# A change to a kernel

A Trainium2 kernel in raw Bass. Each change is traced through the code before it is run; then its result is given, and at the end why.

## The inputs

From the reference program:

~~~python
D_MODEL = 1024
BATCH = 1
SEQ = 256
DEPTH = 2
DEC_BATCH = 1
DEC_SEQ = 64
PAST_LEN = 128
CHUNK = 64
Q_BLOCK = 128
HEAD_DIM = 64
MIX_WIDTH = D_MODEL
H_MEM = 4
MEM_WIDTH = H_MEM * HEAD_DIM
SELF_WIDTH = MIX_WIDTH - MEM_WIDTH
H_A = SELF_WIDTH // (2 * HEAD_DIM)
H_B = SELF_WIDTH // HEAD_DIM
N_MEM = 256
N_BUCKETS = 32
REL_MAX_DIST = 128
D_FF = ((8 * D_MODEL // 3 + 127) // 128) * 128
N_A = DEPTH // 2
N_B = DEPTH - N_A
EPS = 1e-6
NEG_INF = -1e30
SCALE = HEAD_DIM ** -0.5
kernel_name = 'yoco_diff_fox_streaming_step'
~~~

The reference program's inputs, by name, type and shape:

~~~text
x_prompt: float32 [1, 256, 1024]
x_sample: float32 [1, 64, 1024]
mem_prompt: float32 [1, 256, 1024]
cache_a_k: float32 [1, 1, 128, 6, 2, 64]
cache_a_v: float32 [1, 1, 128, 6, 128]
cache_b_k: float32 [1, 128, 12, 64]
cache_b_v: float32 [1, 128, 12, 64]
cache_b_logf: float32 [1, 128, 12]
cache_mem_k: float32 [2, 1, 256, 4, 64]
cache_mem_v: float32 [2, 1, 256, 4, 64]
rel_table: float32 [32, 6]
g_ffn1: float32 [2, 1024]
w_ffn1_in: float32 [2, 1024, 5632]
w_ffn1_out: float32 [2, 2816, 1024]
g_attn: float32 [2, 1024]
g_ffn2: float32 [2, 1024]
w_ffn2_in: float32 [2, 1024, 5632]
w_ffn2_out: float32 [2, 2816, 1024]
w_out: float32 [2, 1024, 1024]
g_mem: float32 [2, 1024]
w_mkv: float32 [2, 1024, 512]
g_qm: float32 [2, 64]
g_km: float32 [2, 64]
w_in_a: float32 [1, 1024, 2560]
g_qa: float32 [1, 64]
g_ka: float32 [1, 64]
lam_q1: float32 [1, 64]
lam_k1: float32 [1, 64]
lam_q2: float32 [1, 64]
lam_k2: float32 [1, 64]
g_sub: float32 [1, 128]
w_in_b: float32 [1, 1024, 1024]
g_qb: float32 [1, 64]
g_kv: float32 [1024]
w_kv: float32 [1024, 1548]
b_f: float32 [12]
g_kb: float32 [64]
~~~

## The kernel

This version passes the check below. Parts that the changes do not touch are left out, as marked.

~~~python
import math
from contextlib import ExitStack
import concourse.bass as bass
import numpy as np
from concourse import mybir
F32 = mybir.dt.float32
F32R = mybir.dt.float32r
ALU = mybir.AluOpType
ACT = mybir.ActivationFunctionType
AX = mybir.AxisListType
P = 128
D = 1024
# ... lines 13 to 16 left out
R = ROWS_P + ROWS_S
HD = 64
H_A, H_B, H_MEM = 6, 12, 4
N_BUCKETS = 32
EPS = 1e-6
SCALE = HD ** -0.5
NEG = -1e30
LAM_INIT = 0.8 - 0.6 * math.exp(-0.3 * 0)
BLK = KD * 256
BLK_OUT = (KF // 2) * P
NREL = ROWS_P + P - 1
GAIN = {n: KD * i for i, n in enumerate(
    ["mem0", "mem1", "ffn1_0", "attn_0", "ffn2_0", "kv", "ffn1_1", "attn_1", "ffn2_1"])}
HGAIN = {n: 9 * KD + i for i, n in enumerate(
    ["qa", "ka", "qm0", "qm1", "km0", "km1", "qb", "kb", "sub"])}
NGAIN = 9 * KD + 9
STAGES = [("in0", 11, 44, KD), ("mkv0", 1, 4, KD), ("mkv1", 1, 4, KD), ("out0", 8, 8, 0), ("pa", 5, 20, KD), ("wo0", 2, 8, 0),
          ("in1", 11, 44, KD), ("out1", 8, 8, 0), ("kv", 3, 12, KD),
          ("in2", 11, 44, KD), ("out2", 8, 8, 0), ("pb", 2, 8, KD), ("wo1", 2, 8, 0),
          ("in3", 11, 44, KD), ("out3", 8, 8, 0)]
PAIR0, TILE0, XN0 = {}, {}, {}
_n = _t = _x = 0
for _name, _pairs, _tiles, _xs in STAGES:
    PAIR0[_name], TILE0[_name], XN0[_name] = _n, _t, _x
    _n, _t, _x = _n + _pairs, _t + _tiles, _x + _xs
NEXT = {a[0]: b[0] for a, b in zip(STAGES, STAGES[1:])}
KIND = {"mkv": BLK, "in": BLK, "out": BLK_OUT, "pa": BLK, "pb": BLK, "wo": BLK, "kv": BLK}
def block_size(stage):
    return KIND[stage.rstrip("0123456789")]
NORM = {"in0": 0, "mkv0": 1, "pa": 2, "in1": 3, "kv": 4, "pb": 5, "in3": 6}
HNORM = {"mkv0": (0, 2, 0), "mkv1": (1, 2, 2), "pa_k": (2, 6, 4), "pa_q": (3, 6, 10), "pa_m": (4, 2, 16),
         "sub": (5, 6, 18), "kv": (6, 6, 24), "pb_m": (7, 2, 30), "pb_q": (8, 6, 32)}
IN_MS = ("pa_q", "pb_m")
HEAD_FREE = {"mkv0": 0, "mkv1": 1, "pa_k": 2, "pa_q": 2, "pa_m": 3, "sub": 5, "kv": 6, "pb_m": 7, "pb_q": 7}
AUX0 = {"mkv0": 0}
AUX0["mkv1"] = AUX0["mkv0"] + 2 + 2
AUX0["pa_k"] = AUX0["mkv1"] + 2 + 2
AUX0["pa_q"] = AUX0["pa_k"] + 6
AUX0["pa_v"] = AUX0["pa_q"] + 4
AUX0["pa_q4"] = AUX0["pa_v"] + 5
AUX0["pa_m"] = AUX0["pa_q4"] + 2
AUX0["kv"] = AUX0["pa_m"] + 2
AUX0["dec"] = AUX0["kv"] + 1 + 6 + 1 + 6
AUX0["pb_m"] = AUX0["dec"] + 2
WF = KD * HD + HD
def offsets(sizes):
    at, table = 0, {}
    for name, n in sizes:
        table[name] = (at, n)
        at += n
    return table, at
EARLY_AT, EARLY = offsets([("gain", NGAIN), ("ones_d", 1), ("eps", 1), ("ident", P)])
SELECT_AT, SELECT = offsets([("selq", 14 + P), ("selo", 15 + P), ("spread", 8 * P)])
LATE_AT, LATE = offsets([("causal", 256), ("zero", 1), ("bf", H_B), ("clf", H_B)])
CHUNKED = [(0, 0, 0, 0, 64), (1, 0, 64, 128, 128), (2, 0, 192, 256, 192), (3, 1, 0, 512, 256), (4, 1, 256, 768, 192)]
SQUARE = [(0, 0, 0, 0, 128), (1, 0, 128, 128, 256), (0, 1, 0, 384, 128), (1, 1, 128, 512, 256), (2, 1, 384, 768, 192)]
SHARE = 96
def attention_units(layer):
    heads, memory = [], []
    for t in range(6):
        if layer == 0:
            heads.append(dict(kind="diff", tile=t, q=[t] * 5, segs=SQUARE,
# ... lines 79 to 94 stand in the diff
LAST = len(START) - 1
HALF_AT = {3: 0, 4: 1}
ROW_BANK = [4, 5, 2, 3, 4, 5]
STORED = {"in1": 16 * 6, "in2": 16 * 7}
UNITS = [attention_units(0), attention_units(1)]
NU = len(UNITS[0])
EW = 1024
DEC = 832
DEC_HI = 640
def encoder_kernel(nc, a):
    ctx = ExitStack()
    with ctx:
        def sb(name, shape, dt=F32, where=ctx):
            return where.enter_context(nc.sbuf_tensor(name, shape, dt))
        def sem(name):
            return ctx.enter_context(nc.semaphore(name))
        raw = [sb(f"raw{s}", [P, BLK]) for s in range(2)]
        whi = [sb(f"whi{s}", [P, BLK], F32R) for s in range(2)]
        wlo = [sb(f"wlo{s}", [P, BLK], F32R) for s in range(2)]
        x = sb("x", [P, KD, R])
        with ExitStack() as region:
            ew12 = sb("ew12", [P, 2, EW], F32, region)
            sb("between", [P, EW], F32, region)
        xhi = sb("xhi", [P, KD, R], F32R)
        xlo = sb("xlo", [P, KD, R], F32R)
        with ExitStack() as region:
            hhi = sb("hhi", [P, KF, R], F32R, region)
            hlo = sb("hlo", [P, KF, R], F32R, region)
        with ExitStack() as region:
            wfs = sb("wfs", [P, WF], F32R, region)
        with ExitStack() as region:
            sb("below", [P, 14 * R], F32, region)
            dec = sb("dec", [P, DEC], F32R, region)
        qk = sb("qk", [P, 14, R])
        vT = sb("vT", [P, 6, R])
        mixhi = sb("mixhi", [P, KD, R], F32R)
        mixlo = sb("mixlo", [P, KD, R], F32R)
        with ExitStack() as region:
            sb("beneath", [P, 8 * R], F32, region)
            memt = sb("memt", [P, KD, N_MEM], F32, region)
        sb("under", [P, 8 * R])
        bias_s = sb("bias_s", [P, H_A, 192])
        dgq = sb("dgq", [P, 2, 4, P])
        minus = sb("minus", [P, P])
        sb("above", [P, 8 * R - H_A * 192 - 9 * P])
        rt0, rt1, rt2 = sb("rt0", [P, R]), sb("rt1", [P, R]), sb("rt2", [P, R])
        with ExitStack() as region:
            turns = sb("turns", [P, DEC + DEC_HI], F32R, region)
        with ExitStack() as region:
            gate = sb("gate", [P, 2, R], F32, region)
            silu = sb("silu", [P, 2, R], F32, region)
            up = sb("up", [P, 2, R], F32, region)
            hid = sb("hid", [P, 2, R], F32, region)
            lz = sb("lz", [P, 3, H_B], F32, region)
            lt = sb("lt", [P, 6, 3, H_B], F32, region)
            sq = sb("sq", [P, 2, R], F32, region)
            wf = sb("wf", [P, WF], F32, region)
        pt = sb("pt", [P, 2, EW])
        ew0 = sb("ew0", [P, EW])
        dg = sb("dg", [P, 2, HD])
        sb("beyond", [P, 2, 4, HD])
        idd = sb("idd", [P, HD])
# ... lines 157 to 189 left out
        gsub = sb("gsub", [P, 1])
        lam = sb("lam", [P, 4])
        nb = sb("nb", [P, 2, 5])
        sm = sb("sm", [P, 2, 5])
        rc = sb("rc", [P, 2, 5])
        lf = sb("lf", [P, 3, H_B])
        lf8 = sb("lf8", [P, 4, H_B])
        lf8_hi = sb("lf8_hi", [P, 3 * H_B + P], F32R)
        lf8_lo = sb("lf8_lo", [P, 3 * H_B + P], F32R)
        zT = qk[0:H_B, 13, :]
        scratch = nc.dram_tensor("bias_scratch", [64, H_A, NREL + 1], F32, kind="Internal").ap()
        pairs = [ctx.enter_context(nc.psum_tensor(f"pair{i}", [P, 1024], F32)) for i in range(2)]
        banks = [pairs[i // 2][:, 512 * (i % 2):512 * (i % 2) + 512] for i in range(4)]
        banks += [ctx.enter_context(nc.psum_tensor(f"bank{i}", [P, 512], F32)) for i in (4, 5)]
        aux = [banks[4], banks[5]]
        OB = ctx.enter_context(nc.psum_tensor("outs", [P, 1024], F32))
        MS, HS = OB[:, 0:512], OB[:, 512:1024]
        def part(array, offsets, name):
            o, n = offsets[name]
            return array[:, o:o + n]
        ident, gain, ones_d, epsc = (part(early, EARLY_AT, n) for n in ("ident", "gain", "ones_d", "eps"))
        selq, selo, spread = (part(select, SELECT_AT, n) for n in ("selq", "selo", "spread"))
        causal, zero, bfb, clf = (part(late, LATE_AT, n) for n in ("causal", "zero", "bf", "clf"))
        def out_tile_of(t):
            return qk[:, t if t < 6 else t + 6, :]
        def tile_a(j):
            return qk[:, 6 + j, :] if j < 6 else qk[:, j - 6, :] if j < 12 else vT[:, j - 12, :] if j < 18 else qk[:, j - 6, :]
        def tile_b(j):
            return qk[:, 6 + j, :] if j < 2 else qk[:, j - 2, :]
        def pair_of(column):
            return spread[:, column * P:(column + 1) * P]
        landed = [sem(f"landed{s}") for s in range(2)]
        hi_ready = [sem(f"hi_ready{s}") for s in range(2)]
        lo_ready = [sem(f"lo_ready{s}") for s in range(2)]
        half_used = sem("half_used")
        acc_ready = sem("acc_ready")
        acc_free = sem("acc_free")
        xn_hi = sem("xn_hi")
        xn_lo = sem("xn_lo")
        sq_ready = sem("sq_ready")
        ssum_step = sem("ssum_step")
        ms_ready = sem("ms_ready")
        root = sem("root")
        r_ready = sem("r_ready")
        hsq_ready = sem("hsq_ready")
        hsq_raw = sem("hsq_raw")
        hlo_ready = sem("hlo_ready")
        hstat = sem("hstat")
        hr_ready = sem("hr_ready")
        aux_ready = sem("aux_ready")
        aux_free = sem("aux_free")
        silu_out = sem("silu_out")
        hid_ready = sem("hid_ready")
        hh_ready = sem("hh_ready")
        hl_ready = sem("hl_ready")
        s_ready = sem("s_ready")
        s_taken = sem("s_taken")
        exp_done = sem("exp_done")
        rc_ready = sem("rc_ready")
        w_ready = sem("w_ready")
        w_first = sem("w_first")
# ... lines 251 to 256 stand in the diff
        o_taken = sem("o_taken")
        mix_hi = sem("mix_hi")
        mix_lo = sem("mix_lo")
        sub_row = sem("sub_row")
        sub_scaled = sem("sub_scaled")
        sub_hi = sem("sub_hi")
        sub_lo = sem("sub_lo")
        sub_rest = sem("sub_rest")
        zeroed = sem("zeroed")
        d_turns = sem("d_turns")
        dec_hi = sem("dec_hi")
        lf_step = sem("lf_step")
        lf_act = sem("lf_act")
        lf_ready = sem("lf_ready")
        wf_hi_ready = sem("wf_hi_ready")
        wf_lo_ready = sem("wf_lo_ready")
        lam_sum = sem("lam_sum")
        lam_exp = sem("lam_exp")
        trel_ready = sem("trel_ready")
        bias_in = sem("bias_in")
        dve_chain = sem("dve_chain")
        d_mem = sem("d_mem")
        d_piece = [sem(f"d_piece{q}") for q in range(LAST)]
        d_piece1 = [sem(f"d_piece1{q}") for q in range(LAST)]
        piece1_hi = sem("piece1_hi")
        ones_there = sem("ones_there")
        d_third = sem("d_third")
        first_half = sem("first_half")
        third_hi = sem("third_hi")
        third_lo = sem("third_lo")
        piece1_lo = sem("piece1_lo")
        piece_hi = sem("piece_hi")
        wo_half = sem("wo_half")
        kv_half = sem("kv_half")
        mkv_half = sem("mkv_half")
        hs_ready = sem("hs_ready")
        hs_free = sem("hs_free")
        wo_half_lo = sem("wo_half_lo")
        piece_lo = sem("piece_lo")
        d_early = sem("d_early")
        d_x = [sem(f"d_x{q}") for q in range(LAST + 1)]
        d_const = sem("d_const")
        d_cache_a = sem("d_cache_a")
        d_cache_b = sem("d_cache_b")
        d_scratch = sem("d_scratch")
        d_bias = sem("d_bias")
        d_out = sem("d_out")
        const_loads = [(select, a["select"]), (late, a["late"]), (hot, a["hot"]), (table, a["table"]),
                       (lamv, a["lamv"])]
        CONST = 16 * len(const_loads)
        weights = {"mkv0": a["w_mkv"][0:2], "mkv1": a["w_mkv"][2:4], "pa": a["w_in_a"], "pb": a["w_in_b"],
                   "kv": a["w_kv"], "wo0": a["w_out"][0:4], "wo1": a["w_out"][4:8],
                   "in0": a["w_ffn1_in"][0:22], "in1": a["w_ffn2_in"][0:22],
                   "in2": a["w_ffn1_in"][22:44], "in3": a["w_ffn2_in"][22:44],
                   "out0": a["w_ffn1_out"][0:16], "out1": a["w_ffn2_out"][0:16],
                   "out2": a["w_ffn1_out"][16:32], "out3": a["w_ffn2_out"][16:32]}
        block = ctx.enter_context(nc.Block())
        @block.sync
        def _(sp):
            def load_pair(stage, i, n):
                size = block_size(stage)
# ... lines 318 to 402 left out
        def _(pe):
# ... lines 404 to 439 left out
            def head_broadcast(hn, f0, w, tiles=None):
                idx, s_n, _ = HNORM[hn]
# ... lines 442 to 446 left out
            def turn_slot(f, src, blocks):
                wait_aux(f)
                for v, lo, n, at in blocks:
                    last = nc.tensor.transpose(aux[f % 2][0:n, at:at + P], src[:, v, lo:lo + n], ident[:])
                last.then_inc(aux_ready, 1)
            def turn_values(f0, src, tiles, chunks):
                f = f0
                for lo, n in chunks:
                    for v0 in range(0, tiles, 4):
                        turn_slot(f, src, [(v, lo, n, (v - v0) * P) for v in range(v0, min(v0 + 4, tiles))])
# ... lines 457 to 577 left out
                        if after:
                            after(2 * i + q)
                body(0, True)
                if after:
                    for i in range(1, 4):
                        body(i, False)
                else:
                    with pe.Fori(1, 4) as i:
                        body(i, False)
            def attention(layer):
                units, u0 = UNITS[layer], NU * layer
                def scores(i):
                    if i >= len(units):
                        return
                    unit, u = units[i], u0 + i
                    pair = banks[2 * (i % 2):2 * (i % 2) + 2]
                    if unit["kind"] == "diff":
                        square_scores(unit["tile"], pair, i, u)
                        return
                    last_of = {seg[1]: n for n, seg in enumerate(unit["segs"])}
                    for n, (c, b, at, _, keys) in enumerate(unit["segs"]):
                        first = n == 0 or unit["segs"][n - 1][1] != b
                        qt = unit["q"][n]
                        fox = unit["kind"] == "fox"
                        if first and i >= 2 and not fox:
                            pe.wait_ge(s_taken, 2 * (u - 2) + b + 1)
                        if fox and n == 0:
                            pe.wait_ge(s_taken, 2 * (u - 2) + 2)
                            for bank, lo, w in ((0, 0, 384), (1, 384, 448)):
                                mm(pair[bank][:, 0:w], pair_of(unit["tile"]), dec[:, lo:lo + w], start=True, stop=False)
                        t = unit["tile"]
                        for h in range(2):
                            own = slice(HD * h, HD * h + HD)
                            q = qk[own, qt if layer else qt + 6, 64 * c:64 * c + 64]
                            if fox:
                                keyed = [(kbT[own, t, 0:keys], 0)] if c < 4 else [
                                    (ckT[own, t, :], 0), (kbT[own, t, ROWS_P:R], PAST)]
                            elif unit["kind"] == "mem":
                                keyed = [(kmT[own, layer, t - 6, :], 0)]
                            else:
                                keyed = [(cmk[own, qt - 6, :], 0)]
                            for k, to in keyed:
                                last = mm(pair[b][own, at + to:at + to + k.shape[-1]], q, k, start=not fox,
                                          stop=not fox or last_of[b] == n and to == keyed[-1][1])
                        if last_of[b] == n:
                            last.then_inc(s_ready, 1)
                def square_scores(t, pair, i, u):
                    if i >= 2:
                        pe.wait_ge(s_taken, 2 * (u - 2) + 2)
                    own = [slice(0, HD), slice(HD, P)]
                    for at, rows, keys in ((0, slice(0, P), P), (P, slice(P, 2 * P), 2 * P)):
                        for h in range(2):
                            mm(pair[h][:, at:at + keys], qk[own[h], t, rows], qk[own[h], 6 + t, 0:keys],
                               start=True, stop=True)
                    sample = slice(ROWS_P, R)
                    for b, at, keyed in ((0, 384, lambda o: ckT[o, t, 0:SHARE]), (1, 384, lambda o: ckT[o, t, SHARE:PAST]),
                                         (1, 384 + PAST - SHARE, lambda o: qk[o, 6 + t, sample])):
                        for o in own:
                            k = keyed(o)
                            last = mm(pair[b][o, at:at + k.shape[-1]], qk[o, t, sample], k, start=True, stop=True)
                        if at != 384 or b == 0:
                            last.then_inc(s_ready, 1)
# ... lines 640 to 645 stand in the diff
                            if diff:
                                pe.wait_ge(w_ready, 2 * u + 1)
                            else:
                                pe.wait_ge(w_first, u - 5)
                            if layer == 0 or i >= 3:
                                pe.wait_ge(pads_clear, 3 * layer + min(i + 1 - 3 * layer, 3))
                            pe.wait_ge(aux_free, aux_by[layer][i])
# ... lines 653 to 659 stand in the diff
                            last = mm(aux[to // 256][:, to % 256:to % 256 + HD], rows, dg[:, u % 2, :],
                                      start=True, stop=True)
                        elif diff:
                            out, qt = aux[to // 256][:, to % 256:to % 256 + P], min(n, 1)
                            mm(out, rows, dgq[:, u % 2, qt, :], start=True, stop=False)
                            if n == 0:
                                pe.wait_ge(w_ready, 2 * u + 2)
                            last = mm(out, ew[u % 3][:, 384 + at:384 + at + P], dgq[:, u % 2, 2 + qt, :],
# ... lines 668 to 679 stand in the diff
                    two = [slice(0, HD), slice(HD, P)]
                    def weights_of(lo, n, h):
                        return w[:, lo:lo + n * P].rearrange("p (c e r) -> p c e r", c=n, e=2)[:, :, h, :]
# ... lines 683 to 693 stand in the diff
                                          start=c == 0, stop=c == 1)
# ... lines 695 to 700 stand in the diff
                                          start=start, stop=stop)
                    else:
                        q = HD
                        mm(OB[:, 0:4 * q], vrow[:, 0, own], w[:, 0:4 * q], start=True, stop=False)
                        mm(OB[:, 2 * q:4 * q], vrow[:, 1, own], w[:, 4 * q:6 * q], start=False, stop=True)
                        mm(OB[:, 4 * q:5 * q], cv[:, own], w[:, 6 * q:7 * q], start=True, stop=False)
                        last = mm(OB[:, 4 * q:5 * q], vrow[:, 2, own], w[:, 7 * q:8 * q], start=False, stop=True)
                    last.then_inc(av_done, 1)
                def sub_rows(tiles):
                    for t in tiles:
                        if t == 0:
                            pe.wait_ge(hr_ready, HNORM["sub"][0] + 1)
                            pe.wait_ge(s_taken, 18)
                        if t >= 4:
                            pe.wait_ge(sub_scaled, t - 3)
                        mm(banks[ROW_BANK[t]][:, 0:R], spread[:, HD * t:HD * t + 1].broadcast_to([P, P]),
                           rs[:, 0:R], start=True, stop=True).then_inc(sub_row, 1)
                def between():
                    pe.wait_ge(pt_first, u0 + step[0] + 1)
                    pe.wait_ge(pt_second, u0 + step[0] + 1)
                step = [0]
                def run_heads_first():
                    pe.wait_ge(acc_free, TILE0["pa"] + 20)
                    scores(1)
                    for i in range(len(units)):
                        step[0] = i
                        turns_of(i)
                        scores(i + 2)
                        if i == 0:
                            between()
                            head_broadcast("pa_q", AUX0["pa_q4"] + 1, R, [5])
                        if i in (2, 3):
                            between()
                            head_broadcast("pa_m", AUX0["pa_m"] + i - 2, R, [i - 2])
                        if i == 7:
                            head_stat("sub", 5, R)
                        values(i)
                        if i == 8:
                            sub_rows(range(4))
                        if i == 0:
                            head_stat("pa_m", 0, R)
                            head_stat("pa_m", 1, R)
                        if i == 2:
                            head_stat("sub", 0, R)
                        if 2 <= i <= 5:
                            head_stat("sub", i - 1, R)
                def query_row(j):
                    pe.wait_ge(hr_ready, HNORM["pb_q"][0] + 1)
                    if j:
                        pe.wait_ge(hs_free, j)
                    mm(HS[:, 0:R], pair_of(j), rs[:, 0:R], start=True, stop=True).then_inc(hs_ready, 1)
                def run_memory_first():
                    turns_of(0)
                    pe.wait_ge(acc_free, TILE0["pb"] + 8)
                    scores(1)
                    head_stat("pb_q", 4, R)
                    head_stat("pb_q", 5, R)
                    values(0)
                    scores(2)
                    turns_of(1)
                    query_row(0)
# ... lines 762 to 849 left out
            V_CHUNKS = [(0, P), (P, P), (256, 64)]
            pe.wait_ge(ones_there, 1)
            for _ in range(15):
# ... lines 853 to 882 left out
            scores_b, attention_b, _ = attention(1)
# ... lines 884 to 922 left out
            def tail_kv(i, j):
                f = AUX0["kv"] + 1
                if i == 1 and j < 3:
                    if j == 0:
                        pe.wait_ge(acc_free, TILE0["kv"] + 12)
                    lo, n = V_CHUNKS[j]
                    turn_slot(f + 2 * j, vT, [(v, lo, n, v * P) for v in range(4)])
                    turn_slot(f + 2 * j + 1, vT, [(v, lo, n, (v - 4) * P) for v in (4, 5)])
                if i == 1 and j == 3:
                    f += 6
                    wait_aux(f)
                    for c, lo in enumerate((0, 128, 192)):
                        last = nc.tensor.transpose(aux[f % 2][:, 16 * c:16 * c + H_B], zT[:, lo:lo + P],
# ... lines 936 to 977 left out
        def _(act):
# ... lines 979 to 988 left out
            def split_half(stage, q):
                slot, half = q // 2, slice(q % 2 * BLK // 2, (q % 2 + 1) * BLK // 2)
# ... lines 991 to 993 left out
                nc.scalar.activation(whi[slot][:, half], raw[slot][:, half], ACT.Copy
# ... lines 995 to 1070 left out
                        nc.scalar.activation(hhi[:, bass.ds(2 * i + c, 1), :], hid[:, c:c + 1, :], ACT.Copy
                                             ).then_inc(hh_ready, 1)
                if after:
                    for i in range(4):
                        body(i, None)
                        after(i)
                with act.Fori(4 if after else 0, 10) as i:
                    body(i, None)
                body(10, block_size(NEXT[stage]))
            def ffn_out(stage, gname, xn, after=None):
                n0, t0 = PAIR0[stage], TILE0[stage]
                def body(i, size):
                    for q in range(2):
                        d = 2 * i + q
                        nsz = size if (size is not None and q == 1) else BLK_OUT
                        if nsz:
                            split_hi(0, n0 + d + 1, nsz, half_used, hu0[stage] + d + 1)
                        last = isinstance(i, int) and d == 7
                        if nsz and not last:
                            split_hi(1, n0 + d + 1, nsz, acc_ready, t0 + d + 1)
                        if xn:
                            act.wait_ge(ssum_step, KD * NORM[xn] + d - 1)
                            act.wait_ge(acc_free, t0 + d + 1)
                            settle()
                            nc.scalar.activation(xhi[:, bass.ds(d, 1), :], x[:, bass.ds(d, 1), :],
                                                 ACT.Identity, scale=gain[:, bass.ds(GAIN[gname] + d, 1)]
                                                 ).then_inc(xn_hi, 1)
                            nc.scalar.activation(sq[:, q, :], x[:, bass.ds(d, 1), :].rearrange("p o r -> p (o r)"),
                                                 ACT.Square).then_inc(sq_ready, 1)
                        if nsz and last:
                            split_hi(1, n0 + d + 1, nsz, acc_ready, t0 + d + 1)
                if after:
                    for i in range(3):
                        body(i, None)
                        after(2 * i + 1)
                else:
                    with act.Fori(0, 3) as i:
                        body(i, None)
                body(3, block_size(NEXT[stage]) if stage in NEXT else 0)
            def mix_out(stage, layer, gname, xn):
                n0, t0 = PAIR0[stage], TILE0[stage]
                for j in range(8):
                    pair, slot, col = j // 4, (j // 2) % 2, j % 2
                    if j == 0:
                        split_hi(0, n0 + 1, BLK, acc_ready, t0 + 2)
                    act.wait_ge(acc_free, t0 + j + 1)
                    input_hi(x[:, j, :], xhi[:, j, :], gname, j)
                    stream_square(NORM[xn], j, x[:, j, :], R)
                    if col == 1 and j > 1:
                        split_hi(slot, n0 + pair + 1, BLK, acc_ready, t0 + j + 1)
            def attention(layer):
                units, u0 = UNITS[layer], NU * layer
                def exps(i, bank):
                    if i >= len(units):
                        return
                    unit, u = units[i], u0 + i
                    act.wait_ge(s_taken, 2 * u + bank + 1)
                    for n, (_, b, _, at, keys) in enumerate(unit["segs"]):
                        if b == bank:
                            v = ew[u % 3][:, at:at + keys]
                            last = nc.scalar.activation(v, v, ACT.Exp, bias=nb[:, u % 2, n:n + 1], scale=-1.0,
                                                        accum_out=sm[:, u % 2, n:n + 1])
# ... lines 1133 to 1139 stand in the diff
                    nc.scalar.activation(pt[:, u % 2, 0:w], aux[0][:, 0:w], ACT.Copy).then_inc(pt_first, 1)
                def out_hi(i):
                    unit, u = units[i], u0 + i
                    t = unit["tile"]
                    act.wait_ge(o_taken, u + 1)
                    if unit["kind"] == "diff":
                        head_square("sub", t, out_tile_of(t), R)
                    elif unit["kind"] == "mem_s":
                        nc.scalar.activation(mixhi[:, 6:8, ROWS_P:R], qk[:, 12:14, ROWS_P:R], ACT.Copy
                                             ).then_inc(mix_hi, 1)
                    else:
                        w = R if unit["kind"] == "fox" else ROWS_P
                        nc.scalar.activation(mixhi[:, t, 0:w], out_tile_of(t)[:, 0:w], ACT.Copy
                                             ).then_inc(mix_hi, 1)
                def sub_tiles_hi(tiles):
                    for t in tiles:
                        act.wait_ge(sub_scaled, t + 1)
                        nc.scalar.activation(mixhi[:, t, :], out_tile_of(t), ACT.Copy).then_inc(sub_hi, 1)
                def first_exps():
                    exps(0, 0)
                    exps(0, 1)
                def out_copy(i):
                    unit, u = units[i], u0 + i
                    act.wait_ge(av_done, u + 1)
                    if unit["kind"] == "mem_s":
                        dst, o = qk[:, 12:14, ROWS_P:R], OB[:, 0:P].rearrange("p (c r) -> p c r", c=2)
                    else:
                        w = R if unit["kind"] == "fox" else ROWS_P
                        dst, o = out_tile_of(unit["tile"])[:, 0:w], OB[:, 0:w]
                    nc.scalar.activation(dst, o, ACT.Copy).then_inc(o_taken, 1)
# ... lines 1170 to 1175 stand in the diff
                    for i in range(len(units)):
                        if i < 7:
                            exps(i + 1, 1)
                        copy_first(i)
                        if i == 7:
                            exps(8, 1)
                            head_root("sub", R)
                        if 1 <= i < 7:
                            out_hi(i - 1)
                        if i == 1:
                            head_root("pa_m", R)
                        exps(i + 2, 0)
                        if i in HALF_AT:
                            split_half("wo0", HALF_AT[i])
                        if i == 8:
                            copy_rest(8)
                    out_hi(6)
                    out_hi(7)
                    split_half("wo0", 2)
                    out_hi(8)
                    sub_tiles_hi(range(6))
                    split_half("wo0", 3)
                def run_memory_first():
                    copy_first(0)
                    exps(1, 0)
                    exps(1, 1)
                    head_root("pb_q", R)
                    copy_first(1)
                    copy_rest(1)
                    out_hi(0)
                    exps(2, 0)
                    exps(2, 1)
                    out_copy(1)
                    out_hi(1)
                    exps(3, 0)
                    exps(3, 1)
                    copy_first(2)
                    copy_rest(2)
                    exps(4, 0)
                    out_copy(2)
                    out_hi(2)
                    for i in range(3, len(units)):
                        if i < 7:
                            exps(i + 1, 1)
                        if i >= 4:
                            out_copy(i - 1)
                        copy_first(i)
                        if i == 7:
                            exps(8, 1)
                        if i >= 4:
                            out_hi(i - 1)
                        if 4 <= i < 6:
                            split_half("wo1", i - 4)
                        exps(i + 2, 0)
                        if i == 7:
                            split_half("wo1", 2)
                            split_half("wo1", 3)
                    out_hi(len(units) - 1)
                return first_exps, run_memory_first if layer else run_heads_first
            hu0 = {"out0": 0, "out1": 8, "out2": 16, "out3": 24}
            act.dma_start(early[:], a["early"]).then_inc(d_early, 16)
            act.dma_start(raw[1][:, 0:256], weights["in0"][1][:, 0:256]).then_inc(d_piece1[0], 16)
# ... lines 1238 to 1315 left out
            def decays_hi(j):
# ... lines 1317 to 1319 left out
                for q, (lo, w) in enumerate(((0, 384), (384, 448))):
                    f = AUX0["dec"] + q
                    act.wait_ge(aux_ready, f + 1)
                    nc.scalar.activation(dec[0:H_B, lo:lo + w], aux[f % 2][0:H_B, 0:w], ACT.Copy
# ... lines 1324 to 1331 left out
        def _(dve):
# ... lines 1333 to 1344 left out
            def split_half(stage, q):
                slot, half = q // 2, slice(q % 2 * BLK // 2, (q % 2 + 1) * BLK // 2)
# ... lines 1347 to 1351 left out
                tt(wlo[slot][:, half], raw[slot][:, half], f32(whi[slot][:, half]), ALU.subtract
# ... lines 1353 to 1361 left out
            def row_norm(stage, w):
                v, half = newton(MS[:, 0:w], P, w, (rt0, rt1, rt2))
                stt(out=r[:, 0:w], in0=v, scalar=-3.0, in1=half, op0=ALU.add, op1=ALU.mult).then_inc(r_ready, 1)
                dve.wait_ge(r_ready, NORM[stage] + 1)
            def head_root(hn, w, tmp=(rt0, rt1, rt2)):
                src = MS if hn in IN_MS else HS
                v, half = newton(src[0:64, 0:w], 64, w, tmp)
                val = tmp[0]
                stt(out=val[0:64, 0:w], in0=v, scalar=-3.0, in1=half, op0=ALU.add, op1=ALU.mult)
                link(stt(out=rs[0:64, 0:w], in0=v, scalar=-3.0, in1=half, op0=ALU.add, op1=ALU.mult))
# ... lines 1372 to 1380 left out
            def take_values(f0, tiles, chunks, dst):
                f = f0
                for c, (_, n) in enumerate(chunks):
# ... lines 1384 to 1394 left out
            def input_lo(src, at, k, w, lo=xlo, hi=xhi):
                stt(out=lo[:, k, 0:w], in0=src, scalar=gain[:, at:at + 1], in1=f32(hi[:, k, 0:w]),
                    op0=ALU.mult, op1=ALU.subtract).then_inc(xn_lo, 1)
            def inputs_lo(stage, gname, src, w, lo=xlo, hi=xhi, tiles=range(KD)):
                for k in tiles:
                    dve.wait_ge(xn_hi, XN0[stage] + k + 1)
                    input_lo(src(k), GAIN[gname] + k, k, w, lo, hi)
# ... lines 1402 to 1508 left out
            def attention(layer):
                units, u0 = UNITS[layer], NU * layer
                def maxima(i, bank):
# ... lines 1512 to 1514 left out
                    if bank == 0 and u >= 3:
                        dve.wait_ge(pt_ready, u - 2)
                    dve.wait_ge(s_ready, 2 * u + bank + 1)
                    for n, (c, b, at, to, keys) in enumerate(unit["segs"]):
# ... lines 1519 to 1522 left out
                        if unit["kind"] == "diff" and c == 2:
# ... lines 1524 to 1526 left out
                        elif unit["kind"] == "diff":
                            add = bias8[:, unit["tile"], 128 - 128 * c:128 - 128 * c + keys]
                        elif unit["kind"] == "fox":
# ... lines 1530 to 1536 left out
                def invert(i, bank, scaled=False):
# ... lines 1538 to 1544 left out
                    if (unit["kind"] == "diff" or bank == 1) and not scaled:
# ... lines 1546 to 1548 left out
                    for n in own:
                        _, _, _, at, keys = unit["segs"][n]
# ... lines 1551 to 1553 left out
                def invert_both(i):
# ... lines 1555 to 1559 left out
                    for n, (_, bank, _, at, keys) in enumerate(unit["segs"]):
# ... lines 1561 to 1564 left out
                def copy_second(i):
                    unit, u = units[i], u0 + i
                    dve.wait_ge(pt_ready, u + 1)
                    if u >= 2:
                        dve.wait_ge(av_done, u - 1)
                    if unit["kind"] == "diff":
                        dst, src = pt[:, u % 2, 256:512], aux[1][:, 0:256]
                    else:
                        w = unit["turned"][1]
                        dst, src = pt[:, u % 2, 512:512 + w], aux[1][:, 0:w]
                    nc.vector.tensor_copy(dst, src).then_inc(pt_second, 1)
                def out_tile(i):
# ... lines 1577 to 1579 left out
                    if unit["kind"] == "mem_s":
                        dst, o = qk[:, 12:14, ROWS_P:R], OB[:, 0:P].rearrange("p (c r) -> p c r", c=2)
                    else:
                        w = R if unit["kind"] in ("fox", "diff") else ROWS_P
# ... lines 1584 to 1835 left out
            def decays_lo(j):
                if j != 3:
                    return
                for q, (lo, w) in enumerate(((0, 384), (384, 448))):
                    f = AUX0["dec"] + q
                    dve.wait_ge(dec_hi, q + 1)
                    tt(dec[32:32 + H_B, lo:lo + w], aux[f % 2][0:H_B, 0:w], f32(dec[0:H_B, lo:lo + w]), ALU.subtract
# ... lines 1843 to 1858 left out
        def _(pool):
# ... lines 1860 to 1885 left out
            def clear_pads(n, pads=(64, 448, 960)):
                for lo in pads:
                    last = nc.gpsimd.memset(ew[n][:, lo:lo + 64], 0.0)
                last.then_inc(pads_clear, 1)
            def attention(layer):
                units, u0 = UNITS[layer], NU * layer
                def normalise(i):
# ... lines 1893 to 1895 left out
                    if unit["kind"] == "diff":
                        if u >= 2:
                            pool.wait_ge(pt_ready, u - 1)
# ... lines 1899 to 1912 left out
                    for n, (_, b, _, at, keys) in enumerate(unit["segs"]):
# ... lines 1914 to 1917 left out
                def out_lo(i):
                    unit, u = units[i], u0 + i
                    t = unit["tile"]
                    if unit["kind"] == "diff":
                        return
                    pool.wait_ge(mix_hi, 3 * layer + i - (6 if layer == 0 else 0) + 1)
                    if unit["kind"] == "mem_s":
                        nc.gpsimd.tensor_tensor(mixlo[:, 6:8, ROWS_P:R], qk[:, 12:14, ROWS_P:R],
                                                mixhi[:, 6:8, ROWS_P:R].bitcast(F32), ALU.subtract).then_inc(mix_lo, 1)
                    else:
                        w = R if unit["kind"] == "fox" else ROWS_P
# ... lines 1929 to 1950 left out
                def run_memory_first():
                    for i in range(len(units)):
                        if 3 <= i < 6:
                            pool.wait_ge(pt_ready, u0 + i - 2)
# ... lines 1955 to 1977 left out
            for half in range(2):
                own = slice(64 * half, 64 * half + 64)
                for dst, first, w in ((bias8, 127 - 64 * half, 256), (bias_s, 127, 192)):
# ... lines 1981 to 2002 left out
def _t5_bucket(rel):
    half = N_BUCKETS // 2
    exact = half // 2
    n = np.abs(rel)
    nf = np.maximum(n, 1).astype(np.float32)
    large = exact + (np.log(nf / np.float32(exact)) / np.float32(math.log(128 / exact))
                     * np.float32(half - exact)).astype(np.int32)
    return np.where(rel > 0, half, 0) + np.where(n < exact, n, np.minimum(large, half - 1))
def _constants():
# ... lines 2012 to 2016 left out
    def turn(first, middle, keys):
        j, k = first + p[:, None], np.arange(keys)[None, :]
        return ((j > k).astype(f) - (j > middle).astype(f)) * (j >= 0)
    chunks = [turn(0, 64 * c + 32, 64 * c + 64) for c in range(4)] + [turn(0, 160, 192)]
    new = turn(64, 160, 192)
    new[0:64] = 0.0
    turns = np.concatenate(chunks + [turn(P, 64 * c + 32, 64 * c + 64) for c in (2, 3)] + [new], axis=1)
# ... lines 2024 to 2082 left out
def kernel(**inputs):
# ... lines 2084 to 2087 left out
    aps = {k[3:]: nc.dram_tensor(k, v.shape, F32, kind="ExternalInput").ap() for k, v in arrays.items()}
    aps.update({k: nc.dram_tensor(k, s, F32, kind="ExternalOutput").ap() for k, s in OUTPUTS.items()})
# ... lines 2090 to 2105 left out
~~~

## The check

Each version is built for the chip and then run in the instruction-level simulator with its race detector on. The run must end, and the outputs must be finite and agree with the reference within bounds. A version can fail by a data race, a semaphore race, a deadlock, NaN or inf, wrong values, a read of memory that it has not written, or a refusal by the build. The simulator fills memory that was never written with NaN and refuses most reads of bytes that still belong to an earlier tile. The race detector takes semaphore waits and drains, with what follows from them, as order. Queue order serves between TensorE's matmuls and transposes, except in the row-tile case below; on another engine it does not order a compute instruction's write after an earlier compute instruction's read, whatever the distance. It also counts as data races, when nothing orders them, two engines on one PSUM bank and 32-partition quadrant, reads included; two matmuls from different row tiles of one tiling mode into one bank and quadrant; and two Pool instructions in which different Q7 cores both read or both write the same 16 partitions, the cores being counted from each operand's start partition. A wait on an engine's compute instruction covers its earlier compute instructions. Most reads of SBUF or PSUM bytes last written under another tensor's name are refused, padding included.

## Change 1, to the kernel above

~~~diff
--- before.py
+++ after.py
@@ -79,16 +79,15 @@
                               turn=[(0, 0, 0), (128, 0, 128), (256, 0, 256), (768, 1, 384), (896, 1, 448)]))
             continue
         heads.append(dict(kind="fox", tile=t, q=[t] * 5, segs=CHUNKED,
-                          turn=[(0, 0, 0), (128, 0, 128), (256, 0, 256), (384, 1, 0),
-                                (512, 0, 384), (640, 1, 128), (768, 1, 256), (896, 1, 384)],
+                          turn=[(0, 0, 0), (128, 0, 128), (256, 0, 256), (512, 0, 384),
+                                (384, 1, 0), (640, 1, 128), (768, 1, 256), (896, 1, 384)],
                           turned=(512, 512)))
     memory.append(dict(kind="mem_s", tile=6, q=[6, 7], segs=[(4, 0, 0, 0, 256), (4, 1, 0, 512, 256)],
-                       turn=[(0, 0, 0), (128, 1, 0), (512, 0, 128), (640, 1, 128)], turned=(256, 256)))
+                       turn=[(0, 0, 0), (512, 0, 128), (128, 1, 0), (640, 1, 128)], turned=(256, 256)))
     for t in (6, 7):
         memory.append(dict(kind="mem", tile=t, q=[t] * 4,
                            segs=[(c, c // 2, 256 * (c % 2), 256 * c, 256) for c in range(4)],
-                           turn=[(0, 0, 0), (128, 1, 0), (256, 0, 128), (384, 1, 128),
-                                 (512, 0, 256), (640, 1, 256), (768, 0, 384), (896, 1, 384)],
+                           turn=[(k * 256 + b * 128, b, k * 128) for b in range(2) for k in range(4)],
                            turned=(512, 512)))
     return memory + heads if layer else heads + memory
 START = [(0, 1), (1, 2), (2, 4), (4, 6), (6, 8)]
@@ -251,6 +250,7 @@
         pads_clear = sem("pads_clear")
         w_second = sem("w_second")
         pt_ready = sem("pt_ready")
+        turned_first = sem("turned_first")
         pt_first = sem("pt_first")
         pt_second = sem("pt_second")
         av_done = sem("av_done")
@@ -640,6 +640,8 @@
                 def turns_of(i):
                     unit, u = units[i], u0 + i
                     diff = unit["kind"] == "diff"
+                    firsts = sum(b == 0 for _, b, _ in unit["turn"])
+                    seconds = 3 if unit["kind"] == "fox" else firsts // 2
                     for n, (at, b, to) in enumerate(unit["turn"]):
                         half = len(unit["turn"]) // 2
                         if n == 0:
@@ -653,7 +655,7 @@
                             if u >= 1:
                                 pe.wait_ge(pt_first, u)
                                 pe.wait_ge(pt_second, u)
-                        if n == half and not diff:
+                        if n == seconds and not diff:
                             pe.wait_ge(w_second, u - 5)
                         rows = ew[u % 3][:, at:at + P]
                         if diff and b == 1:
@@ -668,12 +670,15 @@
                                       start=False, stop=True)
                         else:
                             last = nc.tensor.transpose(aux[b][:, to:to + P], rows, ident[:])
+                            if n == firsts - 1:
+                                last.then_inc(turned_first, 1)
                     last.then_inc(pt_ready, 1)
                 def values(i):
                     unit, u = units[i], u0 + i
                     t, w = unit["tile"], pt[:, u % 2, :]
                     pe.wait_ge(pt_first, u + 1)
-                    pe.wait_ge(pt_second, u + 1)
+                    if unit["kind"] == "diff":
+                        pe.wait_ge(pt_second, u + 1)
                     if u >= 1:
                         pe.wait_ge(o_taken, u)
                     own = slice(t * P, (t + 1) * P)
@@ -683,11 +688,15 @@
                     if unit["kind"] == "mem_s":
                         for q in range(2):
                             for c in range(2):
+                                if c == 1 and q == 0:
+                                    pe.wait_ge(pt_second, u + 1)
                                 for h in range(2):
                                     last = mm(OB[two[h], q * HD:(q + 1) * HD], cmv[:, c, q * P + h * HD:q * P + (h + 1) * HD],
                                               weights_of(512 * c + q * P, 1, h), start=c == 0, stop=c == 1)
                     elif unit["kind"] == "mem":
                         for c in range(2):
+                            if c == 1:
+                                pe.wait_ge(pt_second, u + 1)
                             for h in range(2):
                                 at = (t - 6) * P + h * HD
                                 last = mm(OB[two[h], 0:256], vm[:, layer, c, at:at + HD], weights_of(512 * c, 4, h),
@@ -695,6 +704,8 @@
                     elif unit["kind"] == "fox":
                         for v, out, lo, n, start, stop in ((vrow[:, 0], 0, 0, 4, True, False), (vrow[:, 1], 2, 4, 2, False, True),
                                                            (cv, 4, 6, 1, True, False), (vrow[:, 2], 4, 7, 1, False, True)):
+                            if lo == 4:
+                                pe.wait_ge(pt_second, u + 1)
                             for h in range(2):
                                 at = t * P + h * HD
                                 last = mm(OB[two[h], out * HD:(out + n) * HD], v[:, at:at + HD], weights_of(lo * P, n, h),
@@ -1133,7 +1144,10 @@
                     last.then_inc(exp_done, 1)
                 def copy_first(i):
                     unit, u = units[i], u0 + i
-                    act.wait_ge(pt_ready, u + 1)
+                    if unit["kind"] == "diff":
+                        act.wait_ge(pt_ready, u + 1)
+                    else:
+                        act.wait_ge(turned_first, u - 5)
                     if u >= 2:
                         act.wait_ge(av_done, u - 1)
                     w = 256 if unit["kind"] == "diff" else unit["turned"][0]
@@ -1170,6 +1184,7 @@
                 def copy_rest(i):
                     unit, u = units[i], u0 + i
                     lo, w = 512, unit["turned"][1]
+                    act.wait_ge(pt_ready, u + 1)
                     nc.scalar.activation(pt[:, u % 2, lo:lo + w], aux[1][:, 0:w], ACT.Copy).then_inc(pt_second, 1)
                 def run_heads_first():
                     exps(1, 0)
~~~

### Trace

1. The hunks in order.
 - `attention_units`: the `turn` lists of `fox`, `mem_s` and `mem` are reordered so that `aux[0]` (bank 4) entries come first.
 - A semaphore `turned_first` is added.
 - `turns_of`: `firsts` and `seconds` are computed; the `w_second` wait moves from `half` to `seconds`; `turned_first` is incremented at `n == firsts - 1` for non-diff units.
 - `values`: the wait on `pt_second` stays at the top only for diff; the other kinds wait before their first use of pt columns from 512.
 - `copy_first` (ScalarE) waits `turned_first >= u - 5` for non-diff units.
 - `copy_rest` (ScalarE) gains `act.wait_ge(pt_ready, u + 1)`.

2. Are the triples of `turn` unchanged as sets? For `mem`, b=0 gives (0,0,0), (256,0,128), (512,0,256), (768,0,384), and b=1 gives (128,1,0), (384,1,128), (640,1,256), (896,1,384). These are the old eight. `mem_s` keeps its four and `fox` its eight. Each `aux` column receives the same transposed block, so the layout in `pt` is unchanged.

3. Does `w_second` still precede the first block from score bank 1?
 - `ew` columns 0 to 511 come from bank 0 segments and 512 up from bank 1 in all three kinds (`fox`: to = 0, 128, 256 against 512, 768).
 - `fox`: `seconds` = 3, and entry 3 is (512,0,384). Entries 0 to 2 are at 0, 128, 256.
 - `mem_s`: firsts = 2, seconds = 1, and entry 1 is (512,0,128).
 - `mem`: firsts = 4, seconds = 2, and entry 2 is (512,0,256).
 In every kind the wait stands immediately before the first block at 512 or above. The blocks left before it lie below 512 and rest on `w_first`, as before.

4. Is `turned_first` on the last bank 4 transpose? `fox` has b==0 at n = 0 to 3, so n == 3. `mem_s` gives n == 1 and `mem` n == 3. Each is the last b==0 entry. The Trainium skill's TensorE page states that matmuls start and complete in program order, so this increment covers the earlier transposes. The increment sits in the `else` branch, so diff units do not reach it.

5. Counts. Non-diff units are u = 6, 7, 8 in layer 0 and u = 9 to 17 in layer 1. The increments give 1 for u=6, 4 for u=9, 7 for u=12 and 12 for u=17. `u - 5` gives 1, 4, 7, 12. Only TensorE increments it and only ScalarE waits, so neither a wrong match nor a shortfall arises.

6. Does the earlier `copy_first` collide in PSUM? It reads `aux[0]`, bank 4, while TensorE writes `aux[1]`, bank 5. Each is its own [P, 512] tensor, one full bank. The skill's PSUM page limits collisions to the same bank and quadrant. The next writer of bank 4 is `turns_of(i+1)`, behind `pe.wait_ge(pt_first, u)` and the same on `pt_second`. The `aux` users at i = 2, 3 in layer 0 are behind `between()`, and those are diff units.

7. What else did ScalarE's wait on `pt_ready` order? Every TensorE wait in `turns_of` stands at n == 0 or n == `seconds`, and `seconds <= firsts - 1`. Thus `turned_first` carries the same history as `pt_ready`, except for the trailing bank 5 transposes. What can ScalarE disturb in those? They read `ew[u % 3]` and write bank 5.
 - `exps(i + 2, 0)` writes `ew[(u+2) % 3]`, another slot.
 - Up to u = 14 the next attention unit to use slot u%3 is unit u+3. Its exps wait `s_taken`, incremented after VectorE waited `pt_ready` at (u+3)-2 = u+1, which covers all transposes of unit u. For u=9 that is unit 12 and `pt_ready >= 10`.
 - `sm[:, u % 2]` is rewritten by `exps(i + 2, 0)`. Its reader for unit u stands before the normalisation that `w_second` reports; those lines are partly left out, but `w_second` is in the history of both semaphores, so nothing changed there.

8. Does `copy_rest` read bank 5 early? It is called for layer 0 i=8 and layer 1 i=1 and 2. Previously `copy_first` held the `pt_ready` wait for it; now `copy_rest` has its own. VectorE's `copy_second` has always had `dve.wait_ge(pt_ready, u + 1)`. Both feed `pt_second` from two engines. Can they swap? Unit u's increment follows `pt_ready` u+1, which follows TensorE's `pt_second >= u` at the head of `turns_of`. The increments are therefore chained unit by unit.

9. Which pt columns does `values` read before `pt_second`?
 - `mem_s`: q=0, c=0 reads 0 to 127. The wait precedes c=1 at 512. q=1, c=0 reads 128 to 255, from `copy_first` with w=256. q=1, c=1 comes after the wait.
 - `mem`: c=0 reads 0 to 511, all of `copy_first`; the wait precedes c=1.
 - `fox`: lo=0, n=4 reads 0 to 511; the wait precedes lo=4, then 6 and 7 follow.
 `pe.wait_ge(pt_first, u + 1)` covers the early reads. The writing side, slot u%2, is guarded by `av_done >= u - 1`, and that increment comes after all matmuls of unit u-2.

10. Is the earlier write into `OB[:, 0:512]` safe? `pe.wait_ge(o_taken, u)` still precedes it, so the previous unit's output has been read. MS is the same bank and served `pb_m`. The scores of u=9 use queries that were scaled with those statistics, and `turns_of` waits for weights derived from these scores through VectorE, so that read of MS is already in TensorE's history. The value operands are another question: VectorE's writes between its copies for units u-1 and u lose an order for the first matmuls only. The preparation lines for `vm`, `cmv` and `vrow` are left out, and nothing printed places them inside these windows. `tail_kv` turns `vT` before the second layer's attention.

11. Is there a cycle? `copy_first` waits for an event earlier than before. `values` waits for `pt_second` after `turns_of(i)` has issued everything, and `copy_second` needs only `pt_ready` and `av_done` u-1. `copy_rest(8)` waits for unit 8's `pt_ready`, issued before `values(8)`. No ring closes. By the end of `values` TensorE has waited on `pt_second >= u + 1` in all three kinds, so later `aux` users keep that order. Accumulation flags and regions are unchanged; a wait between two matmuls clears no bits.

12. Weighing. The riskiest new access is ScalarE's read of bank 4 and its following exps while TensorE still turns into bank 5. The separate banks and VectorE's `pt_wait` on slot reuse close it; the latter is the line `dve.wait_ge(pt_ready, u - 2)`. The partial reads in `values` match the copied columns. The remaining doubt lies in left-out lines on VectorE and GpSimd. The forecast is that the version passes.

Verdict before the run: it passes the check (chance of passing: 90 in 100).

### Result

The version passed the check.

## Why change 1 passed

A near version failed with a data race:

~~~text
PsumBankConflict: PSUM bank conflict (core 0): Activation READ(bank4) and the earlier PE WRITE(bank4) both use PSUM bank 4, partitions 0-31, and nothing orders them: the earlier instruction is PE instruction #2512 and engine Activation is only synchronized with PE instructions through #2511.
Prior Instruction I-2790 :  PE Matmult wait:S[w_second]>=1 out=[dt.float32@bank4_set+128:[[512, 128], [1, 128]]] in=[dt.float32@early_set+83:[[211, 128], [1, 128]], dt.float32@ew0_set+512:[[1024, 128], [1, 128]]] start_tensor_calc=True stop_tensor_calc=True is_transpose=True tile_size=(128, 128) tile_position=(0, 0) 
[cut]
~~~

From that version to this one:

~~~diff
--- before.py
+++ after.py
@@ -80,14 +80,13 @@
             continue
         heads.append(dict(kind="fox", tile=t, q=[t] * 5, segs=CHUNKED,
-                          turn=[(0, 0, 0), (128, 0, 128), (256, 0, 256), (384, 1, 0),
-                                (512, 0, 384), (640, 1, 128), (768, 1, 256), (896, 1, 384)],
+                          turn=[(0, 0, 0), (128, 0, 128), (256, 0, 256), (512, 0, 384),
+                                (384, 1, 0), (640, 1, 128), (768, 1, 256), (896, 1, 384)],
                           turned=(512, 512)))
     memory.append(dict(kind="mem_s", tile=6, q=[6, 7], segs=[(4, 0, 0, 0, 256), (4, 1, 0, 512, 256)],
-                       turn=[(0, 0, 0), (128, 1, 0), (512, 0, 128), (640, 1, 128)], turned=(256, 256)))
+                       turn=[(0, 0, 0), (512, 0, 128), (128, 1, 0), (640, 1, 128)], turned=(256, 256)))
     for t in (6, 7):
         memory.append(dict(kind="mem", tile=t, q=[t] * 4,
                            segs=[(c, c // 2, 256 * (c % 2), 256 * c, 256) for c in range(4)],
-                           turn=[(0, 0, 0), (128, 1, 0), (256, 0, 128), (384, 1, 128),
-                                 (512, 0, 256), (640, 1, 256), (768, 0, 384), (896, 1, 384)],
+                           turn=[(k * 256 + b * 128, b, k * 128) for b in range(2) for k in range(4)],
                            turned=(512, 512)))
     return memory + heads if layer else heads + memory
@@ -643,4 +642,5 @@
                     diff = unit["kind"] == "diff"
                     firsts = sum(b == 0 for _, b, _ in unit["turn"])
+                    seconds = 3 if unit["kind"] == "fox" else firsts // 2
                     for n, (at, b, to) in enumerate(unit["turn"]):
                         half = len(unit["turn"]) // 2
@@ -656,5 +656,5 @@
                                 pe.wait_ge(pt_first, u)
                                 pe.wait_ge(pt_second, u)
-                        if n == half and not diff:
+                        if n == seconds and not diff:
                             pe.wait_ge(w_second, u - 5)
                         rows = ew[u % 3][:, at:at + P]
~~~

`copy_first` reads `aux[0]`, bank 4, while TensorE may still be turning blocks into bank 5. It waits `act.wait_ge(turned_first, u - 5)`, incremented at `if n == firsts - 1`. That index is the last `b == 0` block only if all of those come first in `turn`. The reordered lists make it so: n == 3 for `fox` and `mem`, n == 1 for `mem_s`.

The near version kept the interleaved lists. Its message shows a transpose from `ew0` at 512 to bank 4 at 128, waiting `w_second>=1`. Hence u = 6, kind `mem_s`, entry `(512, 0, 128)` at n = 2. With firsts = 2 the increment sat on n = 1, `(128, 1, 0)`. That is likely PE #2511, leaving #2512 unordered against the read (likely `copy_first`'s).

The reordering moves the first block at 512 or above to n = 1, 2 or 3 (`mem_s`, `mem`, `fox`). `if n == seconds and not diff` therefore moves the `w_second` wait there. The old `half` would leave some of those blocks ahead of it (not run).

The deciding rule is in the message and the PSUM page: two engines' accesses to one bank and quadrant must be ordered. By the TensorE page matmuls complete in program order, so one increment covers earlier blocks only.

On a chip. No chip run of this version is shown, and a pass in the simulator leaves that open.

The trace in hindsight. The forecast was right. Step 4 decided it, with step 3 for `w_second` and step 9 for the split reads of `pt`.

Step 6 is false in "The next writer of bank 4 is `turns_of(i+1)`": for i = 8 no such unit exists, and `sub_rows` writes bank 4 through `ROW_BANK[0]` = 4. `values(8)` orders it by waiting for `pt_first` and `pt_second` >= 9. Step 12 is false in "VectorE's `pt_wait`": the semaphore is `pt_ready`.

Steps 7 (reader of `sm`, `s_taken` increments) and 10 (value operands, MS read) rest partly on left-out lines. The result settles for the checker the doubts about VectorE and GpSimd.

To carry over. When a semaphore is signalled at a counted index to release one PSUM bank early, list the sequence for every unit kind and check that no later entry writes that bank. If the sequence is reordered, check that each wait inside it still precedes the first block needing it.
